# Prefetch of part of the output-projection weights during the latent-attention heads, with the input-normalisation prologue regrouped and several small loads reordered

A Trainium2 kernel in Tile, reviewed for correctness before it was run.

## The reference

~~~python
import math
import jax, jax.numpy as jnp
from jax import lax
import numpy as np
D_MODEL = 1024
BATCH = 1
SEQ = 1024
DEPTH = 1
SB_HEADS = 8
SB_HEAD_DIM = 64
SB_WIDTH = SB_HEADS * SB_HEAD_DIM
MLA_HEADS = 8
MLA_NOPE_DIM = 64
MLA_ROPE_DIM = 32
MLA_V_DIM = 64
MLA_Q_RANK = 384
MLA_KV_RANK = 256
MLA_WIDTH = MLA_HEADS * MLA_V_DIM
MLA_QK_DIM = MLA_NOPE_DIM + MLA_ROPE_DIM
Q_BLOCK = 128
ROPE_BASE = 10000.0
EPS = 1e-6
SPLITS = (SB_WIDTH, SB_WIDTH, SB_WIDTH, SB_WIDTH,
          MLA_Q_RANK, MLA_KV_RANK, MLA_ROPE_DIM, MLA_WIDTH,
          D_MODEL, D_MODEL)
IN_WIDTH = int(sum(SPLITS))
SPLIT_POINTS = tuple(int(v) for v in np.cumsum(SPLITS)[:-1])
kernel_name = "hybrid_stickbreaking_mla_adaln_block"
def rmsnorm(x, g):
    xf = x.astype(jnp.float32)
    y = xf * lax.rsqrt(jnp.mean(xf * xf, axis=-1, keepdims=True) + EPS)
    return (y * g.astype(jnp.float32)).astype(x.dtype)
def rope(x, positions):
    r = x.shape[-1]
    inv_freq = ROPE_BASE ** (-jnp.arange(0, r, 2, dtype=jnp.float32) / r)
    ang = positions.astype(jnp.float32)[:, :, None, None] * inv_freq
    cos, sin = jnp.cos(ang), jnp.sin(ang)
    xf = x.astype(jnp.float32)
    x1, x2 = xf[..., : r // 2], xf[..., r // 2:]
    return jnp.concatenate([x1 * cos - x2 * sin, x1 * sin + x2 * cos], axis=-1)
def to_blocks(t):
    b, h, s, d = t.shape
    return t.reshape(b, h, s // Q_BLOCK, Q_BLOCK, d).transpose(2, 0, 1, 3, 4)
def from_blocks(t):
    n, b, h, q, d = t.shape
    return t.transpose(1, 2, 0, 3, 4).reshape(b, h, n * q, d)
def stick_breaking_attention(q, k, v):
    s_len = k.shape[2]
    scale = 1.0 / math.sqrt(q.shape[-1])
    key_idx = jnp.arange(s_len)
    def block(args):
        qb, i = args
        z = jnp.einsum('bhqd,bhkd->bhqk', qb, k) * scale
        q_idx = i * Q_BLOCK + jnp.arange(Q_BLOCK)
        strict = key_idx[None, :] < q_idx[:, None]
        log_one_minus = jnp.where(strict, jax.nn.log_sigmoid(-z), 0.0)
        suffix = lax.cumsum(log_one_minus, axis=3, reverse=True) - log_one_minus
        w = jnp.where(strict, jnp.exp(jax.nn.log_sigmoid(z) + suffix), 0.0)
        return jnp.einsum('bhqk,bhkd->bhqd', w, v)
    n_blk = s_len // Q_BLOCK
    out = lax.map(block, (to_blocks(q), jnp.arange(n_blk)))
    return from_blocks(out)
def latent_attention(q_nope, q_pe, k_nope, k_pe, v):
    s_len = k_nope.shape[2]
    scale = 1.0 / math.sqrt(MLA_QK_DIM)
    key_idx = jnp.arange(s_len)
    def block(args):
        qn, qp, i = args
        sc = (jnp.einsum('bhqd,bhkd->bhqk', qn, k_nope)
              + jnp.einsum('bhqr,bkr->bhqk', qp, k_pe)) * scale
        q_idx = i * Q_BLOCK + jnp.arange(Q_BLOCK)
        causal = key_idx[None, :] <= q_idx[:, None]
        p = jax.nn.softmax(jnp.where(causal, sc, -jnp.inf), axis=-1)
        return jnp.einsum('bhqk,bhkd->bhqd', p, v)
    n_blk = s_len // Q_BLOCK
    out = lax.map(block, (to_blocks(q_nope), to_blocks(q_pe), jnp.arange(n_blk)))
    return from_blocks(out)
def split_heads(t, h):
    b, s, w = t.shape
    return t.reshape(b, s, h, w // h).transpose(0, 2, 1, 3)
def merge_heads(t):
    b, h, s, d = t.shape
    return t.transpose(0, 2, 1, 3).reshape(b, s, h * d)
def setup_inputs(seed: int = 0) -> dict:
    key = jax.random.key(seed)
    ks = jax.random.split(key, 16)
    f32 = jnp.float32
    def nrm(k, shape, fan_in, mult=1.0):
        return jax.random.normal(k, shape, f32) * (mult * fan_in ** -0.5)
    x = jax.random.normal(ks[0], (BATCH, SEQ, D_MODEL), f32)
    c = jax.random.normal(ks[1], (BATCH, D_MODEL), f32)
    positions = jnp.broadcast_to(jnp.arange(SEQ, dtype=jnp.int32), (BATCH, SEQ))
    w_ada = nrm(ks[2], (DEPTH, D_MODEL, 3 * D_MODEL), D_MODEL, 0.2)
    b_ada = jax.random.normal(ks[3], (DEPTH, 3 * D_MODEL), f32) * 0.02
    norm_gain = 1.0 + 0.02 * jax.random.normal(ks[4], (DEPTH, D_MODEL), f32)
    w_in = nrm(ks[5], (DEPTH, D_MODEL, IN_WIDTH), D_MODEL)
    q_norm_gain = 1.0 + 0.02 * jax.random.normal(ks[6], (DEPTH, MLA_Q_RANK), f32)
    w_uq = nrm(ks[7], (DEPTH, MLA_Q_RANK, MLA_HEADS * MLA_QK_DIM), MLA_Q_RANK)
    kv_norm_gain = 1.0 + 0.02 * jax.random.normal(ks[8], (DEPTH, MLA_KV_RANK), f32)
    w_ukv = nrm(ks[9], (DEPTH, MLA_KV_RANK, MLA_HEADS * (MLA_NOPE_DIM + MLA_V_DIM)), MLA_KV_RANK)
    w_branch_a = nrm(ks[10], (DEPTH, SB_WIDTH, D_MODEL), SB_WIDTH)
    w_branch_b = nrm(ks[11], (DEPTH, MLA_WIDTH, D_MODEL), MLA_WIDTH)
    w_out = nrm(ks[12], (DEPTH, D_MODEL, D_MODEL), D_MODEL)
    final_norm_gain = 1.0 + 0.02 * jax.random.normal(ks[13], (D_MODEL,), f32)
    return {"x": x, "c": c, "positions": positions, "w_ada": w_ada, "b_ada": b_ada,
            "norm_gain": norm_gain, "w_in": w_in, "q_norm_gain": q_norm_gain, "w_uq": w_uq,
            "kv_norm_gain": kv_norm_gain, "w_ukv": w_ukv, "w_branch_a": w_branch_a,
            "w_branch_b": w_branch_b, "w_out": w_out, "final_norm_gain": final_norm_gain}
def reference(x, c, positions, w_ada, b_ada, norm_gain, w_in, q_norm_gain, w_uq,
              kv_norm_gain, w_ukv, w_branch_a, w_branch_b, w_out, final_norm_gain):
    b, s, _ = x.shape
    f32 = jnp.float32
    for l in range(DEPTH):
        mod = c @ w_ada[l] + b_ada[l]
        shift, scale, gate = jnp.split(mod, 3, axis=-1)
        h = rmsnorm(x, norm_gain[l]) * (1.0 + scale[:, None, :]) + shift[:, None, :]
        proj = h @ w_in[l]
        (sb_q, sb_k, sb_v, sb_z, c_q, c_kv, k_rot, mla_z, g_a, g_b) = jnp.split(proj, SPLIT_POINTS, axis=-1)
        o_a = stick_breaking_attention(split_heads(sb_q, SB_HEADS).astype(f32),
                                       split_heads(sb_k, SB_HEADS).astype(f32),
                                       split_heads(sb_v, SB_HEADS).astype(f32))
        o_a = merge_heads(o_a).astype(x.dtype)
        y_a = (o_a * jax.nn.silu(sb_z)) @ w_branch_a[l]
        q = (rmsnorm(c_q, q_norm_gain[l]) @ w_uq[l]).reshape(b, s, MLA_HEADS, MLA_QK_DIM)
        q_nope = q[..., :MLA_NOPE_DIM].astype(f32)
        q_pe = rope(q[..., MLA_NOPE_DIM:], positions)
        kv = (rmsnorm(c_kv, kv_norm_gain[l]) @ w_ukv[l]).reshape(b, s, MLA_HEADS, MLA_NOPE_DIM + MLA_V_DIM)
        k_nope = kv[..., :MLA_NOPE_DIM].astype(f32)
        v_b = kv[..., MLA_NOPE_DIM:].astype(f32)
        k_pe = rope(k_rot[:, :, None, :], positions)[:, :, 0, :]
        o_b = latent_attention(q_nope.transpose(0, 2, 1, 3), q_pe.transpose(0, 2, 1, 3),
                               k_nope.transpose(0, 2, 1, 3), k_pe, v_b.transpose(0, 2, 1, 3))
        o_b = merge_heads(o_b).astype(x.dtype)
        y_b = (o_b * jax.nn.silu(mla_z)) @ w_branch_b[l]
        merged = jax.nn.sigmoid(g_a) * y_a + jax.nn.sigmoid(g_b) * y_b
        x = x + gate[:, None, :] * (merged @ w_out[l])
    return rmsnorm(x, final_norm_gain)
_drawn_inputs = setup_inputs
def setup_inputs(seed=0):
    import zlib
    import numpy as np
    out = dict(_drawn_inputs(seed))
    spreads = {}
    factors = {'b_ada': 8.0,
     'norm_gain': 8.0,
     'q_norm_gain': 8.0,
     'w_uq': 7.652,
     'kv_norm_gain': 8.0,
     'w_ukv': 3.111,
     'w_branch_b': 3.296,
     'final_norm_gain': 2.741}
    for name, (base, spread) in spreads.items():
        noise = np.random.default_rng([zlib.crc32(name.encode()), seed]).standard_normal(out[name].shape)
        drawn = base * np.exp(spread * noise) if base else spread * noise
        out[name] = __import__('jax').numpy.asarray(drawn.astype(out[name].dtype))
    for name, factor in factors.items():
        out[name] = (out[name] * factor).astype(out[name].dtype)
    return out
~~~

## The kernel before

This version passed the check below.

Parts that the change does not touch are left out, as marked.

~~~python
import itertools
import math
from contextlib import ExitStack
import concourse.bass as bass
import concourse.tile as tile
from concourse import mybir
from concourse._compat import with_exitstack
from concourse.masks import make_identity
F32 = mybir.dt.float32
F32R = mybir.dt.float32r
BF16 = mybir.dt.bfloat16
I32 = mybir.dt.int32
AF = mybir.ActivationFunctionType
ALU = mybir.AluOpType
PSUM = bass.MemoryType.PSUM
DRAM = bass.MemoryType.DRAM
P = 128
S = 1024
D = 1024
NT = S // P
KD = D // P
HEADS = 8
NPAIR = HEADS // 2
DH = 64
DR = 32
QKD = DH + DR
QR = 384
KVR = 256
COL_Q, COL_K, COL_V, COL_Z = 0, 512, 1024, 1536
COL_CQ = 2048
COL_CKV = COL_CQ + QR
COL_KR = COL_CKV + KVR
COL_MZ = COL_KR + DR
COL_GA = COL_MZ + 512
COL_GB = COL_GA + D
EPS = 1e-6
NEG = -1e30
ROPE_BASE = 10000.0
def hsl(hf):
    return slice(hf * 512, (hf + 1) * 512)
@with_exitstack
def hybrid_layer(ctx: ExitStack, tc: tile.TileContext, x, c, positions, w_ada, b_ada, norm_gain, w_in,
# ... lines 43 to 52 left out
    dram = ctx.enter_context(tc.tile_pool(name="dram", bufs=1, space=DRAM))
    base = ctx.enter_context(tc.tile_pool(name="base", bufs=1, side="left"))
    small = ctx.enter_context(tc.tile_pool(name="small", bufs=4, side="left"))
    PS = {}
    def psum_layout(**bufs):
# ... lines 58 to 60 left out
        PS["pool"] = PS["x"].enter_context(tc.tile_pool(name="psum", bufs=1, space=PSUM, reuse_waits="tile"))
        PS["bufs"] = bufs
    def ps_tile(tag):
        return PS["pool"].tile([P, 512], F32, tag=tag, name="ps_" + tag, bufs=PS["bufs"][tag])
    psum_layout(g=2, s=3, t=2, o=1)
    oa_d = [dram.tile([P, S], F32, name=f"oa_d{m}") for m in range(NPAIR)]
    mz_d = [dram.tile([P, S], F32, name=f"mz_d{m}") for m in range(NPAIR)]
    gate_d = dram.tile([1, D], F32, name="gate_d")
    ga_d = [dram.tile([P, S], F32, name=f"ga_d{m}") for m in range(KD)]
    gb_d = [dram.tile([P, S], F32, name=f"gb_d{m}") for m in range(KD)]
    def copy(eng, o, i):
        if eng == "a":
            nc.scalar.activation(o, i, AF.Copy)
        elif eng == "v":
            nc.vector.tensor_copy(out=o, in_=i)
        else:
            nc.gpsimd.tensor_scalar(out=o, in0=i, scalar1=1.0, scalar2=None, op0=ALU.mult)
    def rd(t):
        return t.bitcast(F32)
    def rest(eng, o, full, hi):
        (nc.vector if eng == "v" else nc.gpsimd).tensor_tensor(out=o, in0=full, in1=rd(hi), op=ALU.subtract)
    ident = base.tile([P, P], F32, name="ident")
    make_identity(nc, ident)
    ones_c = base.tile([P, 1], F32, name="ones_c")
    nc.gpsimd.memset(ones_c, 1.0)
    R_C, R_SH, R_SC, R_NG, R_QG, R_KG, NR = 0, 8, 16, 24, 32, 35, 37
    warm = base.tile([P, 1], F32, name="warm")
    vec = base.tile([NR, P], F32, name="vec")
    col = base.tile([P, NR], F32, name="col")
    scb1 = base.tile([P, 8], F32, name="scb1")
    pos_c = base.tile([P, 8], F32, name="pos_c")
    pos_i = base.tile([8, P], I32, name="pos_i")
    pos_f = pos_i.bitcast(F32)
    def load_vectors():
# ... lines 95 to 101 left out
        ps = ps_tile("t")
        nc.tensor.transpose(out=ps[:, 0:R_QG], in_=vec[0:R_QG], identity=ident[0:R_QG, 0:R_QG])
        nc.vector.tensor_copy(out=col[:, 0:R_QG], in_=ps[:, 0:R_QG])
        nc.vector.tensor_scalar(out=scb1, in0=col[:, R_SC:R_SC + 8], scalar1=1.0, scalar2=None, op0=ALU.add)
    def load_latent_gains():
        ps = ps_tile("t")
        nc.tensor.transpose(out=ps[:, 0:NR], in_=vec, identity=ident[0:NR, 0:NR])
        nc.vector.tensor_copy(out=col[:, R_QG:NR], in_=ps[:, R_QG:NR])
    def load_positions():
        ps = ps_tile("t")
        nc.tensor.transpose(out=ps[:, 0:8], in_=pos_f, identity=ident[0:8, 0:8])
        nc.vector.tensor_copy(out=pos_c, in_=ps[:, 0:8])
    cos_t = base.tile([P, NT, 16], F32, name="cos_t")
    sin_t = base.tile([P, NT, 16], F32, name="sin_t")
    import numpy as np
    inv = np.float32(ROPE_BASE) ** (-np.arange(0, DR, 2, dtype=np.float32) / np.float32(DR))
    inv_t = base.tile([P, 16], F32, name="inv_t")
    for f in range(16):
        nc.gpsimd.memset(inv_t[:, f:f + 1], float(inv[f]))
    def rope_tables(pool):
        eng = nc.vector
        n = [0]
        slots = pool.tile([P, 32, P], F32, name="rp", tag="wa", bufs=3)
        def new(keep):
            if keep is not None:
                return slots[:, keep]
            n[0] += 1
# ... lines 129 to 188 left out
        yield
        def poly_t2(cs):
            r = ts(t2, cs[0], ALU.mult)
            for cc in cs[1:]:
# ... lines 193 to 213 left out
    def newton(r, v, n):
        t = small.tile([P, n], F32, name="nt", tag="nt")
# ... lines 216 to 228 left out
    RW = dict(reuse_waits="tile")
    hp = ExitStack()
    hpool = hp.enter_context(tc.tile_pool(name="hpool", bufs=1, side="left"))
    stage = hp.enter_context(tc.tile_pool(name="stage", bufs=2, side="left"))
    def load_split(src, nk, hi, lo, he="v", le="p", raw=None, pool=None, cap=None):
        if raw is None:
            raw = pool.tile([P, cap or nk, P], F32, name="raw", tag="raw", bufs=2)[:, 0:nk]
# ... lines 236 to 238 left out
    class Job:
# ... lines 240 to 243 left out
        def prep(self):
            if self.w is None:
                hi = self.pool.tile([P, self.cap, P], F32R, name="whi", tag="whi", bufs=2)[:, 0:self.nk]
                lo = self.pool.tile([P, self.cap, P], F32R, name="wlo", tag="wlo", bufs=2)[:, 0:self.nk]
# ... lines 248 to 280 left out
    hh = [hpool.tile([P, S], F32R, name=f"hh{k}") for k in range(KD)]
    hl = [hpool.tile([P, S], F32R, name=f"hl{k}") for k in range(KD)]
# ... lines 283 to 285 left out
    def qk(name):
        return sbp.tile([P, S], F32R, name=name, tag="qk", bufs=9)
# ... lines 288 to 312 left out
    def load_v(m):
        st = pairs[m]
        st.v = sbp.tile([P, NT, 2, P], F32R, name=f"v{m}", tag="v", bufs=2)
        nc.sync.dma_start(out=rd(st.v), in_=v_d[:, :, m])
    def evac_z(m):
        st = pairs[m]
        def f(hf, ps):
            if hf == 0:
                st.zs = sbp.tile([P, S], F32, name=f"zs{m}", tag="zs", bufs=2)
# ... lines 322 to 325 left out
    def evac_mz(m):
        def f(hf, ps):
            t = evp.tile([P, 512], F32, name="ev", tag="ev")
# ... lines 329 to 332 left out
    def evac_g(dst):
        def f(hf, ps):
            t = evp.tile([P, 512], F32, name="ev", tag="ev")
# ... lines 336 to 342 left out
    v_d = dram.tile([P, NT, NPAIR, 2, P], F32, name="v_d")
    traced = nc.cur_bb.bb.instructions
    WA_PE = {0: (2, 3, 4), 1: (3, 7), 2: (3,), 4: (7,), 6: (7,)}
    PAIR_OF = [0, 1, 2, 2, 4, 4, 6, 6]
    last_of = {}
    def pin_engines(first):
        for i in list(traced[first:]):
            prev = last_of.get(i.engine)
            if prev is not None:
                tc.add_manual_dep(i, prev.name, mybir.DependencyInfo(mybir.DependencyClass.NoSync,
# ... lines 353 to 357 left out
    with tc.tile_pool(name="start", bufs=1, **RW, side="right") as st:
        was, accs, mods, w3r, w3, xts, vos, hts, pts, ssr = {}, {}, {}, {}, {}, {}, {}, {}, {}, {}
        WC = 512 + 2 * P
        for t in range(NT):
            if t < 4:
                xts[t] = st.tile([P, D], F32, name=f"x{t}")
            else:
                xts[t] = rd(stage.tile([P, KD, P], F32R, name=f"x{t}", tag="whi" if t < 6 else "wlo")).rearrange(
                    "p k n -> p (k n)")
        for k in range(KD):
            w3[k] = [st.tile([P, WC], F32R, name=f"w3{n}{k}") for n in "hl"]
        qk0 = stage.tile([P, 2, 512], F32, name="qk0", tag="raw")
# ... lines 370 to 373 left out
        def load_wa(k):
            was[k] = st.tile([P, 2, KD, 2 * P], F32, name="wa", tag="wa", bufs=3)[:, :, :, 0:width(k)]
            for k0 in (0, 4):
                for s in range(2):
                    load(out=was[k][:, s, k0:k0 + 4], in_=wada[:, k0:k0 + 4, s * D + k * P:s * D + k * P + width(k)])
        def load_x(t):
            load(out=xts[t], in_=xf[t * P:(t + 1) * P, :])
        def load_w(k):
            w3r[k] = st.tile([P, WC], F32, name="w3r", tag="w3r", bufs=3)
# ... lines 383 to 387 left out
        def split_w_lo(k):
            rest("v", w3[k][1], w3r[k], w3[k][0])
        def square(t):
            if t in (0, 2, 4, 6):
                ssr[t // 2] = [small.tile([P, 2], F32, name=n, tag=n) for n in ("ss", "r")]
            ss = ssr[t // 2][0]
            jk = stage.tile([P, KD, P], F32, name="jk", tag="raw")
            nc.scalar.activation(jk.rearrange("p k n -> p (k n)"), xts[t], AF.Square, accum_out=ss[:, t % 2:t % 2 + 1])
        def mean_sq(g):
            ss = ssr[g][0]
            nc.vector.tensor_scalar(out=ss, in0=ss, scalar1=1.0 / D, scalar2=EPS, op0=ALU.mult, op1=ALU.add)
        def root(g):
            nc.scalar.activation(ssr[g][1], ssr[g][0], AF.Sqrt)
        def inverse(g):
            ss, r = ssr[g]
            nc.vector.reciprocal(out=r, in_=r)
            newton(r, ss, 2)
        def scale_x(t, eng):
            r = ssr[t // 2][1][:, t % 2:t % 2 + 1]
            if eng == "a":
                nc.scalar.activation(xts[t], xts[t], AF.Copy, scale=r)
            else:
                (nc.vector if eng == "v" else nc.gpsimd).tensor_scalar(out=xts[t], in0=xts[t], scalar1=r, scalar2=None,
                                                                       op0=ALU.mult)
        accu = {}
        def mod_first(k):
            accs[k] = st.tile([P, 2, 2 * P], F32, name="acc", tag="acc", bufs=2)[:, :, 0:width(k)]
# ... lines 415 to 417 left out
            else:
                nc.scalar.activation(accs[k], wa[:, :, 0, :], AF.Copy, scale=c0)
        def mod_acc(k, a, b):
            for kk in range(a, b):
                if kk not in WA_PE.get(k, ()):
                    nc.vector.scalar_tensor_tensor(out=accs[k], in0=was[k][:, :, kk, :],
                                                   scalar=col[:, R_C + kk:R_C + kk + 1], in1=accs[k], op0=ALU.mult,
                                                   op1=ALU.add)
        def mod_kk(k):
            pts["m", k] = ps_tile("t")
            kks = WA_PE.get(k, ())
            for n, (kk, j, s) in enumerate(itertools.product(kks, range(width(k) // P), range(2))):
                nc.tensor.matmul(out=pts["m", k][:, 2 * j + s:2 * j + s + 1],
                                 lhsT=was[k][:, s, kk, j * P:(j + 1) * P], rhs=col[:, R_C + kk:R_C + kk + 1],
                                 start=n == 0, stop=False)
        def mod_sum(k):
            nj = width(k) // P
            for j, s in itertools.product(range(nj), range(2)):
                nc.tensor.matmul(out=pts["m", k][:, 2 * j + s:2 * j + s + 1], lhsT=accs[k][:, s, j * P:(j + 1) * P],
                                 rhs=ones_c, start=False, stop=s == 1 and j == nj - 1)
        def keep_warm(units):
            if 0 not in accu:
                accu[0] = [ps_tile(t) for t in "ggssso"]
# ... lines 441 to 444 left out
        def mod_out(k0):
            pm = pts["m", k0]
            for j in range(width(k0) // P):
                k = k0 + j
                ab = mods[k] = small.tile([P, 2], F32, name="ab", tag="ab", bufs=KD)
# ... lines 450 to 459 left out
        def h_hi(k, q, a=0, b=4):
            ab, cs = mods[k], slice(a * P, b * P)
            if a == 0:
                hts[k, q] = st.tile([P, 512], F32, name="ht", tag="ht", bufs=2)
            for o in (hh[k][:, q * 512 + a * P:q * 512 + b * P], hts[k, q][:, cs]):
                nc.scalar.activation(o, pts[k, q][:, cs], AF.Identity, bias=ab[:, 1:2], scale=ab[:, 0:1])
        def h_lo(k, q, a=0, b=4):
            hs = slice(q * 512 + a * P, q * 512 + b * P)
            rest("v", hl[k][:, hs], hts[k, q][:, a * P:b * P], hh[k][:, hs])
        def product(k, q, unit, term):
            if q not in accu:
                accu[q] = [ps_tile(t) for t in "ggssso"]
            w = w3[k][1 if term == 1 else 0]
            m = (hl if term == 2 else hh)[k]
            fl = dict(start=k == 0 and term == 0, stop=k == KD - 1 and term == 2)
            if unit < 4:
                tsl = slice((4 * q + unit) * P, (4 * q + unit + 1) * P)
                nc.tensor.matmul(out=accu[q][unit], lhsT=m[:, tsl], rhs=w[:, 0:512], **fl)
            else:
                c0 = 512 + (unit - 4) * P
                nc.tensor.matmul(out=accu[q][unit], lhsT=w[:, c0:c0 + P], rhs=m[:, hsl(q)], **fl)
        def by_term(k, q, term):
            for u in range(6):
# ... lines 483 to 487 left out
        def store_v(q, t, pool=st, tag="wa", bufs=3):
            if pool is st and t % 2 == 0:
                vos[0] = st.tile([P, 2, NPAIR, 2, P], F32R, name="vo", tag="wa", bufs=3)
            vo = vos[0][:, t % 2] if pool is st else pool.tile([P, NPAIR, 2, P], F32R, name="vo", tag=tag, bufs=bufs)
            split_v(vo, accu[q][t], "a")
            nc.sync.dma_start(out=v_d[:, 4 * q + t], in_=rd(vo))
        first = len(traced)
        load_vectors()
        for t in range(4):
# ... lines 497 to 502 left out
        load_w(2)
        square(0)
        square(1)
        mean_sq(0)
        root(0)
        inverse(0)
        scale_x(0, "p")
        square(2)
        square(3)
        scale_x(1, "v")
        mod_first(0)
        mod_acc(0, 1, 2)
        mean_sq(1)
        root(1)
        inverse(1)
        scale_x(2, "a")
        mod_acc(0, 2, 8)
        keep_warm(range(5))
        mod_kk(0)
        keep_warm(range(3))
        mod_sum(0)
        scale_x(3, "a")
# ... lines 525 to 527 left out
        turn(0, 0)
        keep_warm((4,))
        split_w_lo(0)
        h_hi(0, 0)
# ... lines 532 to 535 left out
        mod_first(1)
        mod_acc(1, 1, 4)
        h_lo(0, 0)
        mod_acc(1, 4, 8)
        split_w_hi(1)
        split_w_lo(1)
        LOADS = {1: ((load_w, 4), (load_w, 5), (load_wa, 6)), 2: ((load_w, 6), (load_x, 6), (load_x, 7)),
                 3: ((load_w, 7),)}
        for n in range(1, KD):
# ... lines 545 to 548 left out
            if PAIR_OF[n] == n:
                if n == 1:
                    mod_kk(n)
                mod_sum(n)
                mod_out(n)
            turn(n, 0)
            if n in (3, 5):
                mod_kk(n + 1)
            by_term(k, 0, 1)
            if n == 1:
                mod_kk(n + 1)
            if n in (1, 2, 4):
                mod_first(2 if n == 1 else n + 2)
                mod_acc(2 if n == 1 else n + 2, 1, 4)
            h_hi(n, 0)
            if n < KD - 1:
                split_w_hi(n + 1)
            by_term(k, 0, 2)
            if n == 6:
                for g in (2, 3):
                    mean_sq(g)
                    root(g)
            h_lo(n, 0)
            if n in (1, 3, 5):
                mod_acc(n + 1, 4, 8)
            if n == 6:
                inverse(2)
                scale_x(4, "p")
                scale_x(5, "v")
                inverse(3)
                scale_x(6, "a")
                scale_x(7, "v")
            if n < KD - 1:
                split_w_lo(n + 1)
            else:
                load_positions()
                load_latent_gains()
            if n in (3, 5):
                square(n + 1)
                square(n + 2)
        turn(0, 1)
        h_hi(0, 1)
# ... lines 591 to 602 left out
        turn(2, 1)
# ... lines 604 to 606 left out
        for k in range(1, KD):
            if k < KD - 1:
                for term in range(3):
                    by_term(k, 1, term)
                    if term == 0 and k + 2 < KD:
                        turn(k + 2, 1)
                        h_hi(k + 2, 1)
# ... lines 614 to 619 left out
    WT_BUFS = [6]
    evx = ExitStack()
    evp = evx.enter_context(tc.tile_pool(name="evp", bufs=2, **RW, side="right"))
    sbx = ExitStack()
    sbp = sbx.enter_context(tc.tile_pool(name="sbp", bufs=1, **RW, side="right"))
    anchor = [None]
    QE = "v"
    def weights_t(pool, w, i, wts):
        for j0 in range(0, i + 1, 4):
            nb = min(4, i + 1 - j0)
            pt = ps_tile("t")
            for b in range(nb):
                anchor[0] = nc.tensor.transpose(out=pt[:, b * P:(b + 1) * P], in_=w[:, (j0 + b) * P:(j0 + b + 1) * P],
                                                identity=ident)
            key = j0 // 4
            if key not in wts:
                wts[key] = (pool.tile([P, 4, 256], F32R, name="wth", tag="wt", bufs=WT_BUFS[0]),
                            pool.tile([P, 4, 256], F32R, name="wtl", tag="wt", bufs=WT_BUFS[0]))
# ... lines 638 to 642 left out
    def weighted_v(pool, odd, i, wts, vtile, zs, og, pool_add=False):
# ... lines 644 to 650 left out
        tmp = pool.tile([P, 256], F32, name="otmp", tag="otmp", bufs=2)
# ... lines 652 to 660 left out
    diag1 = sbp.tile([P, S], BF16, name="diag1")
# ... lines 662 to 664 left out
    def sb_scores(m, h, i):
        st = pairs[m]
        w = (i + 1) * P
        beta = sbp.tile([P, S], F32, name="beta", tag="sg", bufs=4)
        surv = sbp.tile([P, S], F32, name="surv", tag="sg", bufs=4)
# ... lines 670 to 683 left out
    def sb_pair(m):
        st = pairs[m]
        og = sbp.tile([P, S], F32, name=f"oga{m}", tag="og", bufs=1)
# ... lines 687 to 717 left out
    VLS = 21
    TAILF = 4
# ... lines 720 to 741 left out
    ones_r = base.tile([P, 1], F32R, name="ones_r")
    nc.vector.tensor_copy(out=ones_r, in_=ones_c)
    gsum = sbp.tile([P, D], F32, name="gsum")
    def gate_sum():
        wgs = {}
        def load_g(k):
            wgs[k] = sbp.tile([P, D], F32, name="wg", tag="wg", bufs=2)
# ... lines 749 to 763 left out
        gr = [sbp.tile([P, D], F32R, name=f"gr{i}", tag="wg", bufs=2) for i in range(2)]
# ... lines 765 to 768 left out
        for hf in range(2):
# ... lines 770 to 772 left out
            row = evp.tile([P, 512], F32, name="grow", tag="ev")[0:1]
# ... lines 774 to 793 left out
    lat = latx.enter_context(tc.tile_pool(name="lat", bufs=1, **RW, side="right"))
    ckv_h = lat.tile([P, 2, S], F32R, name="ckv_h")
    ckv_l = lat.tile([P, 2, S], F32R, name="ckv_l")
    cqx = ExitStack()
    cqp = cqx.enter_context(tc.tile_pool(name="cqp", bufs=1, **RW, side="right"))
    cq_h = cqp.tile([P, 3, S], F32R, name="cq_h")
    cq_l = cqp.tile([P, 3, S], F32R, name="cq_l")
    kpe = cqp.tile([2 * DR, S], F32R, name="kpe")
    kpe_h, kpe_l = kpe[0:DR], kpe[DR:2 * DR]
    rq = cqp.tile([P, NT], F32, name="rq")
    uqx = ExitStack()
    uqw = uqx.enter_context(tc.tile_pool(name="uqw", bufs=1, **RW, side="right"))
    wqh = uqw.tile([P, 3, 768], F32R, name="wqh")
    wql = uqw.tile([P, 3, 768], F32R, name="wql")
    def load_wuq(k):
        raw = stage.tile([P, KD, P], F32, name="raw", tag="raw").rearrange("p k n -> p (k n)")[:, 0:768]
# ... lines 810 to 814 left out
    with tc.tile_pool(name="latw", bufs=2, **RW, side="right") as lp:
        LCF = "024"
        wch = lp.tile([P, KD, 672], F32R, name="wch", bufs=1)
        wcl = lp.tile([P, KD, 672], F32R, name="wcl", bufs=1)
        for c0 in range(0, 672, P):
            wc = min(P, 672 - c0)
            raw = stage.tile([P, KD, P], F32, name="raw", tag="raw")
# ... lines 822 to 826 left out
        inv_w = lp.tile([P, 2], F32, name="inv_w", bufs=1)
# ... lines 828 to 846 left out
        for t in range(NT):
# ... lines 848 to 856 left out
            ss = small.tile([P, 2], F32, name="ssl", tag="ssl")
            cn = lp.tile([P, 672], F32, name="cn", tag="cn")
            nc.scalar.activation(cn[:, 0:384], pq[:, 0:384], AF.Square, accum_out=ss[:, 0:1])
            nc.scalar.activation(cn[:, 384:640], pk[:, 0:256], AF.Square, accum_out=ss[:, 1:2])
            v = small.tile([P, 2], F32, name="vl", tag="vl")
            nc.vector.tensor_tensor(out=v, in0=ss, in1=inv_w, op=ALU.mult)
            nc.vector.tensor_scalar(out=v, in0=v, scalar1=EPS, scalar2=None, op0=ALU.add)
            r = small.tile([P, 2], F32, name="rl", tag="rl")
# ... lines 865 to 869 left out
            kr = lp.tile([P, 64], F32, name="kr", tag="kr", bufs=1)
# ... lines 871 to 882 left out
    up = upx.enter_context(tc.tile_pool(name="uqs", bufs=1, **RW, side="right"))
    oop = ctx.enter_context(tc.tile_pool(name="oop", bufs=1, side="left", **RW))
    def o_tiles(name):
        return [[oop.tile([P, S], F32R, name=f"{name}{n}{m}", tag="oo", bufs=8) for m in range(NPAIR)] for n in range(2)]
    mlax = ExitStack()
    mla = mlax.enter_context(tc.tile_pool(name="mla", bufs=1, **RW, side="left"))
    q_d = dram.tile([P, NT, HEADS * QKD], F32, name="q_d")
    kt = [mla.tile([QKD, 2, S], F32R, name=f"kt{b}") for b in range(2)]
    cmask = mla.tile([P, 512], F32, name="cmask")
# ... lines 892 to 894 left out
    SCALE = 1.0 / math.sqrt(QKD)
    LAG, OGB, YSTEPS, AVL, KVI, QI = 4, 2, 104, 3, 4, 4
    CH = 1
    AVP = 7
    SPR = 5
    SP2 = 7
    OGE = "p"
    UQF, UQE = [int(c) for c in "56"], 0
    rs_d = [dram.tile([NT, P], F32, name=f"rs_d{h}") for h in range(HEADS)]
    oa_t = o_tiles("oa")
    ya_d = [dram.tile([P, S], F32, name=f"ya_d{m}") for m in range(KD)]
    LOA = "pv"
    LOB = "pp"
    def load_o(src, dst, n, LO):
        for m in range(n):
            for hf in range(2):
                s = hsl(hf)
                t = oop.tile([P, 512], F32, name="oraw", tag="gl", bufs=2)
# ... lines 913 to 915 left out
    def evac_ya(m):
        def f(hf, ps):
            s = hsl(hf)
            g = oop.tile([P, 512], F32, name="gl", tag="gl", bufs=2)
# ... lines 920 to 929 left out
    URB = 7
    KVT = "tot"
    k_d = dram.tile([P, NPAIR - 1, 2, S], F32, name="k_d")
    vb_d = dram.tile([P, NT, NPAIR - 1, 2, P], F32, name="vb_d")
    wk, wv = [[up.tile([P, 2, 512], F32R, name=f"w{nm}{n}") for n in "hl"] for nm in "kv"]
    for k in range(2):
        raw = up.tile([P, S], F32, name="ur", tag="ur", bufs=URB)
# ... lines 937 to 944 left out
    def kv_unit(kind, m, hf):
# ... lines 946 to 961 left out
        elif kind == "k":
            kk = up.tile([P, 2, 512], F32R, name="kk", tag="ur", bufs=URB)
# ... lines 964 to 966 left out
        else:
# ... lines 968 to 971 left out
            vo = up.tile([P, NPAIR - 1, 2, P], F32R, name="vv", tag="ur", bufs=URB)
# ... lines 973 to 986 left out
    def head_kv(h):
        st = hd[h]
        st.k = kt[h % 2][:, 0], kt[h % 2][:, 1]
        st.v = mla.tile([P, NT, P], F32R, name="vb", tag="vb", bufs=2)
# ... lines 991 to 996 left out
    KVQ = [int(c) for c in "01232222"]
    for t in range(NT):
# ... lines 999 to 1005 left out
        qn = up.tile([P, HEADS * QKD], F32, name="qn", tag="qn", bufs=4)
        for b in range(2):
            nc.scalar.activation(qn[:, b * 384:(b + 1) * 384], pq[b][:, 0:384], AF.Copy, scale=rq[:, t:t + 1])
        qv = qn.rearrange("p (h d) -> p h d", d=QKD)
        x1, x2 = qv[:, :, DH:DH + 16], qv[:, :, DH + 16:QKD]
        cb = cos_t[:, t:t + 1, :].broadcast_to([P, HEADS, 16])
        sb = sin_t[:, t:t + 1, :].broadcast_to([P, HEADS, 16])
        rt = up.tile([P, 4, HEADS, 16], F32, name="rt", tag="rt", bufs=2)
        for n, (a, b) in enumerate(((x1, cb), (x2, sb), (x1, sb), (x2, cb))):
            nc.vector.tensor_tensor(out=rt[:, n], in0=a, in1=b, op=ALU.mult)
        nc.vector.tensor_tensor(out=x1, in0=rt[:, 0], in1=rt[:, 1], op=ALU.subtract)
        nc.vector.tensor_tensor(out=x2, in0=rt[:, 2], in1=rt[:, 3], op=ALU.add)
        nc.sync.dma_start(out=q_d[:, t], in_=qn)
        advance(kvg, KVQ[t])
        if t in UQF:
            advance(filler, 1)
        if t > 3:
            b, n = divmod(t - 4, 2)
            copy("ap"[b], kt[b][DH:QKD, n], rd((kpe_h, kpe_l)[n]))
    advance(kvg, 100)
    advance(filler, UQE)
    if 1:
        tc.keep_in_program_order(nc.scalar.activation(warm, ones_c, AF.Exp))
    upx.close()
    uqx.close()
# ... lines 1031 to 1033 left out
    obp = ctx.enter_context(tc.tile_pool(name="obp", bufs=1, side="right", **RW))
    ob_t = [[obp.tile([P, S], F32R, name=f"ob{n}{m}") for m in range(NPAIR)] for n in range(2)]
    mwx = ExitStack()
    mw = mwx.enter_context(tc.tile_pool(name="mw", bufs=1, **RW, side="left"))
    def head_q(h):
        st = hd[h]
        qh = mw.tile([QKD, S], F32R, name="qh", tag="qt", bufs=4)
        ql = mw.tile([QKD, S], F32R, name="ql", tag="qt", bufs=4)
        st.q = (qh, ql)
        qn = mw.tile([P, NT, QKD], F32, name="qn", tag="qn", bufs=2)
        nc.sync.dma_start(out=qn, in_=q_d[:, :, h * QKD:(h + 1) * QKD])
        for hf in range(2):
            pt = ps_tile("t")
            for t in range(4):
                nc.tensor.transpose(out=pt[0:QKD, t * P:(t + 1) * P], in_=qn[:, 4 * hf + t], identity=ident)
            if QE == "v":
                copy("a", qh[:, hsl(hf)], pt[0:QKD])
                rest("v", ql[:, hsl(hf)], pt[0:QKD], qh[:, hsl(hf)])
            else:
                ft = mla.tile([P, 512], F32, name="ft", tag="vtb", bufs=2)
                copy("a", ft[0:QKD], pt[0:QKD])
                copy("p", qh[:, hsl(hf)], ft[0:QKD])
                rest("p", ql[:, hsl(hf)], ft[0:QKD], qh[:, hsl(hf)])
    def mla_scores(h, i):
        st = hd[h]
        w = (i + 1) * P
        sc = mw.tile([P, S], F32, name="sc", tag="sc", bufs=LAG + 2)
        mx = small.tile([P, 2], F32, name="mx", tag="mx")
        qc = slice(i * P, (i + 1) * P)
        (qh, ql), (kh, kl) = st.q, st.k
        chunks = list(range(0, w, 512))
        for n, c0 in enumerate(chunks):
            wc = min(512, w - c0)
            diag = c0 + wc == w
            ps = ps_tile("s")
            cs = slice(c0, c0 + wc)
            nc.tensor.matmul(out=ps[:, 0:wc], lhsT=qh[:, qc], rhs=kh[:, cs], start=True, stop=False)
            nc.tensor.matmul(out=ps[:, 0:wc], lhsT=qh[:, qc], rhs=kl[:, cs], start=False, stop=False)
            anchor[0] = nc.tensor.matmul(out=ps[:, 0:wc], lhsT=ql[:, qc], rhs=kh[:, cs], start=False, stop=True)
            nc.vector.tensor_tensor_reduce(out=sc[:, cs], in0=ps[:, 0:wc],
                                           in1=cmask[:, 512 - wc:512] if diag else cmask[:, 0:1].broadcast_to([P, wc]),
                                           scale=-SCALE, scalar=mx[:, n - 1:n] if n and CH else 3e38, op0=ALU.add, op1=ALU.min,
                                           accum_out=mx[:, n:n + 1])
        if len(chunks) == 2 and not CH:
            nc.vector.tensor_tensor(out=mx[:, 0:1], in0=mx[:, 0:1], in1=mx[:, 1:2], op=ALU.min)
        if i == 0:
            st.rs = small.tile([P, NT], F32, name="rs", tag="rs", bufs=3)
        rs = st.rs[:, i:i + 1]
        nc.scalar.activation(sc[:, 0:w], sc[:, 0:w], AF.Exp, bias=mx[:, len(chunks) - 1:len(chunks)] if CH else mx[:, 0:1], scale=-1.0,
                             accum_out=rs)
        return sc
    def spread_sums(h, i0, n):
        st = hd[h]
        iv = slice(i0, i0 + n)
        nc.vector.reciprocal(out=st.rs[:, iv], in_=st.rs[:, iv])
        pt = ps_tile("t")
        nc.tensor.transpose(out=pt[0:n, 0:P], in_=st.rs[:, iv], identity=ident)
        rt = small.tile([NT, P], F32, name="rst", tag="rst", bufs=2)
        copy("a", rt[0:n], pt[0:n, 0:P])
        nc.sync.dma_start(out=rs_d[h][iv], in_=rt[0:n])
        nc.sync.dma_start(out=st.rb[(h % 2) * 64:(h % 2) * 64 + 64, i0 * P:(i0 + n) * P],
                          in_=rs_d[h][iv].rearrange("(a i) p -> a (i p)", a=1).broadcast_to([64, n * P]))
    def mla_heads():
        psum_layout(**dict(zip("gsto", (int(v) for v in "2231"))))
        todo, avs = [], []
        ogs = {}
        WT_BUFS[0] = 8
        def fin(item):
            h, i, sc = item
            key = (h, i // 2)
            wts = live.setdefault(key, {})
            weights_t(mw, sc, i, wts)
            if i == SPR and h < HEADS - 1:
                spread_sums(h, 0, NT)
            if h == HEADS - 1 and i == 1:
                spread_sums(h, 0, NT // 2)
            if h == HEADS - 1 and i == SP2:
                spread_sums(h, NT // 2, NT // 2)
            if i % 2:
# ... lines 1113 to 1138 left out
        for h in range(HEADS):
            if h % 2 == 0:
                zs = mw.tile([P, S], F32, name="zsb", tag="zsb", bufs=1)
                nc.sync.dma_start(out=zs, in_=mz_d[h // 2])
                hd[h].rb = hd[h + 1].rb = mw.tile([P, S], F32, name="rb", tag="rb", bufs=1)
                ogs[h // 2] = (mw.tile([P, S], F32, name="ogb", tag="ogb", bufs=OGB), zs)
            for i in range(NT):
                if i == KVI and 0 < h < HEADS - 1:
                    head_kv(h + 1)
                if i == QI and h + 1 < HEADS:
                    head_q(h + 1)
                todo.append((h, i, mla_scores(h, i)))
                yield
                pump()
                if len(todo) > LAG:
                    fin(todo.pop(0))
                    yield
        while todo:
            pump()
            fin(todo.pop(0))
            yield
        while avs:
            pump()
    step, done, total = 0, 0, 2 * len(yajobs) - len(UQF) - UQE
    FP = [int(v) for v in "1 1 5 7 33 36 43 91 103 123 124 132 132".split()]
    IA = 110
    heads = mla_heads()
    while True:
        if not advance(heads, 1):
            break
        step += 1
        want = sum(step >= v for v in FP) if FP else min(total, total * step // YSTEPS)
        if want > done:
            if step >= IA:
                with tc.issue_after(anchor[0].ins):
                    advance(filler, want - done)
            else:
# ... lines 1176 to 1180 left out
    fin = ctx.enter_context(tc.tile_pool(name="fin", bufs=1, side="left", **RW))
    mg = o_tiles("mg")
    for n in range(2):
        mg[n] += [fin.tile([P, S], F32R, name=f"mg{n}{m}") for m in range(NPAIR, KD)]
    def evac_yb(m):
        def f(hf, ps):
            s = hsl(hf)
            g = fin.tile([P, 512], F32, name="gbl", tag="ld", bufs=12)
            y = fin.tile([P, 512], F32, name="yal", tag="ld", bufs=12)
            nc.sync.dma_start(out=g, in_=gb_d[m][:, s])
            nc.sync.dma_start(out=y, in_=ya_d[m][:, s])
            nc.vector.tensor_tensor(out=g, in0=ps, in1=g, op=ALU.mult)
            nc.vector.tensor_tensor(out=y, in0=y, in1=g, op=ALU.add)
            copy("a", mg[0][m][:, s], y)
            rest("v", mg[1][m][:, s], y, mg[0][m][:, s])
        return f
    wos = []
    YBT = "gg,ts,ts"
    def load_wo():
        for hf in range(2):
            hi, lo = [fin.tile([P, KD, 512], F32R, name=f"wo{n}{hf}") for n in "hl"]
            wos.append((hi, lo))
            for k in range(KD):
                raw = fin.tile([P, 512], F32, name="rawo", tag="rawo", bufs=4)
                nc.sync.dma_start(out=raw, in_=wo[:, k, hsl(hf)])
                copy("a", hi[:, k], raw)
                rest("v", lo[:, k], raw, hi[:, k])
                yield
    ybjobs = []
    for m in range(KD):
        ybjobs.append(Job(oop, wbb[:, :, m * P:(m + 1) * P], NPAIR, ob_t, evac_yb(m), he="a", le="v",
                          tags=YBT.split(",")[m % 3]))
    filler = run_jobs(ybjobs)
    loader = load_wo()
    for n in range(16):
        advance(filler, 1)
        if n % 2 == 0:
            advance(loader, 1)
    gate = fin.tile([P, D], F32, name="gate")
    fgain = fin.tile([P, D], F32, name="fgain")
    nc.sync.dma_start(out=gate, in_=gate_d.broadcast_to([P, D]))
    nc.sync.dma_start(out=fgain, in_=final_norm_gain.unsqueeze(0).broadcast_to([P, D]))
    class Row:
        def __init__(self, t):
            self.t, self.x, self.y, self.n = t, [None] * 2, [None] * 2, 0
            self.ss = small.tile([P, 3], F32, name="ssf", tag="ssf")
            self.acc = small.tile([P, 1], F32, name="accf", tag="accf")
        def part(self, hf, c0, wc, tag):
            tsl, n = slice(self.t * P, (self.t + 1) * P), self.n
            if self.x[hf] is None:
                self.x[hf] = fin.tile([P, 512], F32, name="xr", tag="ld", bufs=12)
                self.y[hf] = fin.tile([P, 512], F32, name="yr", tag="ld", bufs=12)
                nc.sync.dma_start(out=self.x[hf], in_=xf[tsl, hsl(hf)])
            hi, lo = wos[hf]
            cs, gs = slice(c0, c0 + wc), slice(hf * 512 + c0, hf * 512 + c0 + wc)
            ps = ps_tile(tag)
            for k in range(KD):
                for i, (m, w) in enumerate(((mg[0], hi), (mg[0], lo), (mg[1], hi))):
                    nc.tensor.matmul(out=ps[:, 0:wc], lhsT=m[k][:, tsl], rhs=w[:, k, cs],
                                     start=k == 0 and i == 0, stop=k == KD - 1 and i == 2)
            xv, yv = self.x[hf][:, cs], self.y[hf][:, cs]
            nc.vector.tensor_tensor(out=yv, in0=ps[:, 0:wc], in1=gate[:, gs], op=ALU.mult)
            self.added = nc.vector.tensor_tensor(out=xv, in0=xv, in1=yv, op=ALU.add)
            self.squared = nc.scalar.activation(yv, xv, AF.Square, accum_out=self.ss[:, n:n + 1])
            nc.gpsimd.tensor_tensor(out=xv, in0=xv, in1=fgain[:, gs], op=ALU.mult)
            if n == 0:
                nc.vector.tensor_scalar(out=self.acc, in0=self.ss[:, 0:1], scalar1=1.0 / D, scalar2=EPS, op0=ALU.mult,
                                        op1=ALU.add)
            else:
                nc.vector.scalar_tensor_tensor(out=self.acc, in0=self.ss[:, n:n + 1], scalar=1.0 / D, in1=self.acc,
                                               op0=ALU.mult, op1=ALU.add)
            self.n += 1
        def close(self):
            tsl, acc = slice(self.t * P, (self.t + 1) * P), self.acc
            r = small.tile([P, 1], F32, name="rf", tag="rf")
            nt = small.tile([P, 1], F32, name="nf", tag="nf")
            nc.scalar.activation(r, acc, AF.Sqrt)
            nc.vector.reciprocal(out=r, in_=r)
            nc.vector.scalar_tensor_tensor(out=nt, in0=r, scalar=acc, in1=r, op0=ALU.mult, op1=ALU.mult)
            nc.vector.tensor_scalar(out=nt, in0=nt, scalar1=-0.5, scalar2=1.5, op0=ALU.mult, op1=ALU.add)
            for hf in range(2):
                nc.vector.tensor_scalar(out=self.y[hf], in0=self.x[hf], scalar1=r, scalar2=nt, op0=ALU.mult,
                                        op1=ALU.mult)
                nc.sync.dma_start(out=of[tsl, hsl(hf)], in_=self.y[hf])
    tags = itertools.cycle("sgt")
    rows = [Row(t) for t in range(4)]
# ... lines 1267 to 1278 left out
_INS = ["x", "c", "positions", "w_ada", "b_ada", "norm_gain", "w_in", "q_norm_gain", "w_uq", "kv_norm_gain", "w_ukv",
        "w_branch_a", "w_branch_b", "w_out", "final_norm_gain"]
def kernel(**inputs):
# ... lines 1282 to 1286 left out
    for name in _INS:
        a = np.ascontiguousarray(inputs[name])
        arrays["in_" + name] = a
        args.append(nc.dram_tensor("in_" + name, a.shape, mybir.dt.from_np(a.dtype), kind="ExternalInput").ap())
    o = nc.dram_tensor("out_0", (1, S, D), F32, kind="ExternalOutput").ap()
# ... lines 1292 to 1296 left out
~~~

## The change

The change shortens the two ends of the kernel. At the start, the row statistics are handled four rows at a time, half of the first squares move to the vector engine, and warm-up matmuls run while the small vectors are still loading. Near the end, three of the eight chunks of the first half of `w_out` are loaded and split into high and low parts during the last attention head, in a small pool of their own. The final stage then loads five chunks instead of eight for that half, and the gate and gain loads queue behind the last branch loads.

~~~diff
--- before.py
+++ after.py
@@ -90,16 +90,17 @@
     scb1 = base.tile([P, 8], F32, name="scb1")
     pos_c = base.tile([P, 8], F32, name="pos_c")
     pos_i = base.tile([8, P], I32, name="pos_i")
     pos_f = pos_i.bitcast(F32)
-    def load_vectors():
+    def load_vectors(before):
         nc.scalar.dma_start(out=vec[R_C:R_C + 8], in_=c.rearrange("a (k p) -> (a k) p", p=P))
         nc.scalar.dma_start(out=vec[R_SH:R_SH + 16], in_=b_ada[:, 0:2 * D].rearrange("a (k p) -> (a k) p", p=P))
         nc.scalar.dma_start(out=vec[R_NG:R_NG + 8], in_=norm_gain.rearrange("a (k p) -> (a k) p", p=P))
         nc.scalar.activation(warm, ones_c, AF.Sqrt)
         nc.scalar.dma_start(out=pos_i, in_=positions.rearrange("a (k p) -> (a k) p", p=P))
         nc.scalar.dma_start(out=vec[R_QG:R_QG + 3], in_=q_norm_gain.rearrange("a (k p) -> (a k) p", p=P))
         nc.scalar.dma_start(out=vec[R_KG:R_KG + 2], in_=kv_norm_gain.rearrange("a (k p) -> (a k) p", p=P))
+        before()
         ps = ps_tile("t")
         nc.tensor.transpose(out=ps[:, 0:R_QG], in_=vec[0:R_QG], identity=ident[0:R_QG, 0:R_QG])
         nc.vector.tensor_copy(out=col[:, 0:R_QG], in_=ps[:, 0:R_QG])
         nc.vector.tensor_scalar(out=scb1, in0=col[:, R_SC:R_SC + 8], scalar1=1.0, scalar2=None, op0=ALU.add)
@@ -386,25 +387,30 @@
         def split_w_hi(k):
             copy("a", w3[k][0], w3r[k])
         def split_w_lo(k):
             rest("v", w3[k][1], w3r[k], w3[k][0])
-        def square(t):
-            if t in (0, 2, 4, 6):
-                ssr[t // 2] = [small.tile([P, 2], F32, name=n, tag=n) for n in ("ss", "r")]
-            ss = ssr[t // 2][0]
-            jk = stage.tile([P, KD, P], F32, name="jk", tag="raw")
-            nc.scalar.activation(jk.rearrange("p k n -> p (k n)"), xts[t], AF.Square, accum_out=ss[:, t % 2:t % 2 + 1])
+        def square(t, eng="a"):
+            g = t // 4
+            if g not in ssr:
+                ssr[g] = [small.tile([P, 4], F32, name=n, tag=n) for n in ("ss", "r")]
+            out = ssr[g][0][:, t % 4:t % 4 + 1]
+            jk = stage.tile([P, KD, P], F32, name="jk", tag="raw").rearrange("p k n -> p (k n)")
+            if eng == "a":
+                nc.scalar.activation(jk, xts[t], AF.Square, accum_out=out)
+            else:
+                nc.vector.tensor_tensor_reduce(out=jk, in0=xts[t], in1=xts[t], scale=1.0, scalar=0.0, op0=ALU.mult,
+                                               op1=ALU.add, accum_out=out)
         def mean_sq(g):
             ss = ssr[g][0]
             nc.vector.tensor_scalar(out=ss, in0=ss, scalar1=1.0 / D, scalar2=EPS, op0=ALU.mult, op1=ALU.add)
         def root(g):
             nc.scalar.activation(ssr[g][1], ssr[g][0], AF.Sqrt)
         def inverse(g):
             ss, r = ssr[g]
             nc.vector.reciprocal(out=r, in_=r)
-            newton(r, ss, 2)
+            newton(r, ss, 4)
         def scale_x(t, eng):
-            r = ssr[t // 2][1][:, t % 2:t % 2 + 1]
+            r = ssr[t // 4][1][:, t % 4:t % 4 + 1]
             if eng == "a":
                 nc.scalar.activation(xts[t], xts[t], AF.Copy, scale=r)
             else:
                 (nc.vector if eng == "v" else nc.gpsimd).tensor_scalar(out=xts[t], in0=xts[t], scalar1=r, scalar2=None,
@@ -491,9 +497,9 @@
             vo = vos[0][:, t % 2] if pool is st else pool.tile([P, NPAIR, 2, P], F32R, name="vo", tag=tag, bufs=bufs)
             split_v(vo, accu[q][t], "a")
             nc.sync.dma_start(out=v_d[:, 4 * q + t], in_=rd(vo))
         first = len(traced)
-        load_vectors()
+        load_vectors(lambda: keep_warm(range(2)))
         for t in range(4):
             load_x(t)
         load_wa(0)
         load_w(0)
@@ -501,28 +507,24 @@
         load_w(1)
         load_wa(2)
         load_w(2)
         square(0)
-        square(1)
+        square(1, "v")
+        square(2)
+        square(3, "v")
         mean_sq(0)
         root(0)
         inverse(0)
         scale_x(0, "p")
-        square(2)
-        square(3)
         scale_x(1, "v")
+        scale_x(2, "a")
+        scale_x(3, "a")
+        keep_warm(range(3))
+        mod_kk(0)
+        keep_warm(range(1))
         mod_first(0)
-        mod_acc(0, 1, 2)
-        mean_sq(1)
-        root(1)
-        inverse(1)
-        scale_x(2, "a")
-        mod_acc(0, 2, 8)
-        keep_warm(range(5))
-        mod_kk(0)
-        keep_warm(range(3))
+        mod_acc(0, 1, 8)
         mod_sum(0)
-        scale_x(3, "a")
         mod_out(0)
         nc.vector.tensor_copy(out=pos_f, in_=pos_i)
         split_w_hi(0)
         turn(0, 0)
@@ -564,26 +566,21 @@
             if n < KD - 1:
                 split_w_hi(n + 1)
             by_term(k, 0, 2)
             if n == 6:
-                for g in (2, 3):
-                    mean_sq(g)
-                    root(g)
+                mean_sq(1)
+                root(1)
             h_lo(n, 0)
             if n in (1, 3, 5):
                 mod_acc(n + 1, 4, 8)
             if n == 6:
-                inverse(2)
+                inverse(1)
                 scale_x(4, "p")
                 scale_x(5, "v")
-                inverse(3)
                 scale_x(6, "a")
                 scale_x(7, "v")
             if n < KD - 1:
                 split_w_lo(n + 1)
-            else:
-                load_positions()
-                load_latent_gains()
             if n in (3, 5):
                 square(n + 1)
                 square(n + 2)
         turn(0, 1)
@@ -599,8 +596,10 @@
         for u, e in ((4, "v"), (5, "a")):
             by_unit(7, 0, (u,))
             copy(e, qk0[:, u - 4], accu[0][u])
         by_unit(0, 1, range(6))
+        load_positions()
+        load_latent_gains()
         turn(2, 1)
         h_hi(2, 1)
         h_lo(2, 1)
         rope = rope_tables(st)
@@ -1032,17 +1031,25 @@
     latx.close()
     evx.close()
     obp = ctx.enter_context(tc.tile_pool(name="obp", bufs=1, side="right", **RW))
     ob_t = [[obp.tile([P, S], F32R, name=f"ob{n}{m}") for m in range(NPAIR)] for n in range(2)]
+    NPRE = 3
+    wop = ctx.enter_context(tc.tile_pool(name="wop", bufs=1, side="right", **RW))
+    wo_pre = [wop.tile([P, NPRE, 512], F32R, name=f"wop{n}") for n in "hl"]
+    def split_wo(raw, k, hf, hi, lo):
+        nc.sync.dma_start(out=raw, in_=wo[:, k, hsl(hf)])
+        copy("a", hi, raw)
+        rest("v", lo, raw, hi)
     mwx = ExitStack()
     mw = mwx.enter_context(tc.tile_pool(name="mw", bufs=1, **RW, side="left"))
+    pinned = {}
     def head_q(h):
         st = hd[h]
         qh = mw.tile([QKD, S], F32R, name="qh", tag="qt", bufs=4)
         ql = mw.tile([QKD, S], F32R, name="ql", tag="qt", bufs=4)
         st.q = (qh, ql)
         qn = mw.tile([P, NT, QKD], F32, name="qn", tag="qn", bufs=2)
-        nc.sync.dma_start(out=qn, in_=q_d[:, :, h * QKD:(h + 1) * QKD])
+        pinned["sp"] = nc.sync.dma_start(out=qn, in_=q_d[:, :, h * QKD:(h + 1) * QKD])
         for hf in range(2):
             pt = ps_tile("t")
             for t in range(4):
                 nc.tensor.transpose(out=pt[0:QKD, t * P:(t + 1) * P], in_=qn[:, 4 * hf + t], identity=ident)
@@ -1069,18 +1076,18 @@
             cs = slice(c0, c0 + wc)
             nc.tensor.matmul(out=ps[:, 0:wc], lhsT=qh[:, qc], rhs=kh[:, cs], start=True, stop=False)
             nc.tensor.matmul(out=ps[:, 0:wc], lhsT=qh[:, qc], rhs=kl[:, cs], start=False, stop=False)
             anchor[0] = nc.tensor.matmul(out=ps[:, 0:wc], lhsT=ql[:, qc], rhs=kh[:, cs], start=False, stop=True)
-            nc.vector.tensor_tensor_reduce(out=sc[:, cs], in0=ps[:, 0:wc],
+            pinned["v"] = nc.vector.tensor_tensor_reduce(out=sc[:, cs], in0=ps[:, 0:wc],
                                            in1=cmask[:, 512 - wc:512] if diag else cmask[:, 0:1].broadcast_to([P, wc]),
                                            scale=-SCALE, scalar=mx[:, n - 1:n] if n and CH else 3e38, op0=ALU.add, op1=ALU.min,
                                            accum_out=mx[:, n:n + 1])
         if len(chunks) == 2 and not CH:
             nc.vector.tensor_tensor(out=mx[:, 0:1], in0=mx[:, 0:1], in1=mx[:, 1:2], op=ALU.min)
         if i == 0:
             st.rs = small.tile([P, NT], F32, name="rs", tag="rs", bufs=3)
         rs = st.rs[:, i:i + 1]
-        nc.scalar.activation(sc[:, 0:w], sc[:, 0:w], AF.Exp, bias=mx[:, len(chunks) - 1:len(chunks)] if CH else mx[:, 0:1], scale=-1.0,
+        pinned["a"] = nc.scalar.activation(sc[:, 0:w], sc[:, 0:w], AF.Exp, bias=mx[:, len(chunks) - 1:len(chunks)] if CH else mx[:, 0:1], scale=-1.0,
                              accum_out=rs)
         return sc
     def spread_sums(h, i0, n):
         st = hd[h]
@@ -1161,13 +1168,18 @@
             pump()
     step, done, total = 0, 0, 2 * len(yajobs) - len(UQF) - UQE
     FP = [int(v) for v in "1 1 5 7 33 36 43 91 103 123 124 132 132".split()]
     IA = 110
+    WPS = [112, 117, 122]
     heads = mla_heads()
     while True:
         if not advance(heads, 1):
             break
         step += 1
+        if step in WPS:
+            k = WPS.index(step)
+            with tc.issue_after(pinned["sp"].ins), tc.issue_after(pinned["a"].ins), tc.issue_after(pinned["v"].ins):
+                split_wo(oop.tile([P, 512], F32, name="rawp", tag="gl", bufs=2), k, 0, wo_pre[0][:, k], wo_pre[1][:, k])
         want = sum(step >= v for v in FP) if FP else min(total, total * step // YSTEPS)
         if want > done:
             if step >= IA:
                 with tc.issue_after(anchor[0].ins):
@@ -1181,15 +1193,16 @@
     fin = ctx.enter_context(tc.tile_pool(name="fin", bufs=1, side="left", **RW))
     mg = o_tiles("mg")
     for n in range(2):
         mg[n] += [fin.tile([P, S], F32R, name=f"mg{n}{m}") for m in range(NPAIR, KD)]
+    yloads = []
     def evac_yb(m):
         def f(hf, ps):
             s = hsl(hf)
             g = fin.tile([P, 512], F32, name="gbl", tag="ld", bufs=12)
             y = fin.tile([P, 512], F32, name="yal", tag="ld", bufs=12)
             nc.sync.dma_start(out=g, in_=gb_d[m][:, s])
-            nc.sync.dma_start(out=y, in_=ya_d[m][:, s])
+            yloads.append(nc.sync.dma_start(out=y, in_=ya_d[m][:, s]))
             nc.vector.tensor_tensor(out=g, in0=ps, in1=g, op=ALU.mult)
             nc.vector.tensor_tensor(out=y, in0=y, in1=g, op=ALU.add)
             copy("a", mg[0][m][:, s], y)
             rest("v", mg[1][m][:, s], y, mg[0][m][:, s])
@@ -1197,15 +1210,13 @@
     wos = []
     YBT = "gg,ts,ts"
     def load_wo():
         for hf in range(2):
-            hi, lo = [fin.tile([P, KD, 512], F32R, name=f"wo{n}{hf}") for n in "hl"]
-            wos.append((hi, lo))
-            for k in range(KD):
-                raw = fin.tile([P, 512], F32, name="rawo", tag="rawo", bufs=4)
-                nc.sync.dma_start(out=raw, in_=wo[:, k, hsl(hf)])
-                copy("a", hi[:, k], raw)
-                rest("v", lo[:, k], raw, hi[:, k])
+            k0 = NPRE if hf == 0 else 0
+            tiles = [fin.tile([P, KD - k0, 512], F32R, name=f"wo{n}{hf}") for n in "hl"]
+            wos.append([[wo_pre[n][:, k] if k < k0 else tiles[n][:, k - k0] for k in range(KD)] for n in range(2)])
+            for k in range(k0, KD):
+                split_wo(fin.tile([P, 512], F32, name="rawo", tag="rawo", bufs=4), k, hf, wos[hf][0][k], wos[hf][1][k])
                 yield
     ybjobs = []
     for m in range(KD):
         ybjobs.append(Job(oop, wbb[:, :, m * P:(m + 1) * P], NPAIR, ob_t, evac_yb(m), he="a", le="v",
@@ -1213,14 +1224,15 @@
     filler = run_jobs(ybjobs)
     loader = load_wo()
     for n in range(16):
         advance(filler, 1)
-        if n % 2 == 0:
+        if n % 3 == 0 and n < 15:
             advance(loader, 1)
     gate = fin.tile([P, D], F32, name="gate")
     fgain = fin.tile([P, D], F32, name="fgain")
-    nc.sync.dma_start(out=gate, in_=gate_d.broadcast_to([P, D]))
-    nc.sync.dma_start(out=fgain, in_=final_norm_gain.unsqueeze(0).broadcast_to([P, D]))
+    with tc.issue_after(yloads[-1].ins):
+        nc.sync.dma_start(out=gate, in_=gate_d.broadcast_to([P, D]))
+        nc.sync.dma_start(out=fgain, in_=final_norm_gain.unsqueeze(0).broadcast_to([P, D]))
     class Row:
         def __init__(self, t):
             self.t, self.x, self.y, self.n = t, [None] * 2, [None] * 2, 0
             self.ss = small.tile([P, 3], F32, name="ssf", tag="ssf")
@@ -1235,9 +1247,9 @@
             cs, gs = slice(c0, c0 + wc), slice(hf * 512 + c0, hf * 512 + c0 + wc)
             ps = ps_tile(tag)
             for k in range(KD):
                 for i, (m, w) in enumerate(((mg[0], hi), (mg[0], lo), (mg[1], hi))):
-                    nc.tensor.matmul(out=ps[:, 0:wc], lhsT=m[k][:, tsl], rhs=w[:, k, cs],
+                    nc.tensor.matmul(out=ps[:, 0:wc], lhsT=m[k][:, tsl], rhs=w[k][:, cs],
                                      start=k == 0 and i == 0, stop=k == KD - 1 and i == 2)
             xv, yv = self.x[hf][:, cs], self.y[hf][:, cs]
             nc.vector.tensor_tensor(out=yv, in0=ps[:, 0:wc], in1=gate[:, gs], op=ALU.mult)
             self.added = nc.vector.tensor_tensor(out=xv, in0=xv, in1=yv, op=ALU.add)
~~~

## The check

The check is the build for the chip, then a run in the instruction-level simulator with its race detector on. The run must end, and the outputs must be finite and agree with the reference within bounds. The ways it can end:

A. it passes
B. a data race: two accesses to the same memory (SBUF, PSUM or DRAM) that nothing orders, a PSUM bank conflict among them
C. a semaphore race: a wait that different increments can meet, or an increment or clear that is not ordered with a wait and can change what the wait sees
D. deadlock or hang: instructions wait on each other for ever, whether the build finds the cycle, the simulator stops, or the run times out
E. NaN or inf turns up in an output or on the way
F. wrong values: finite, but they differ from the reference by more than the check allows
G. a read of memory that was never written or still holds another tile's data, or an access out of bounds
H. the build refuses the kernel: no space, an operand or instruction that the hardware rules do not allow, or a check of the builder such as low-precision accumulation
I. the chip stops the program with an error

## The review, before the run

**SBUF space (least trusted).** `wop` adds 2 × 3 × 512 × 4 B = 12 KiB per partition while the attention pools are live.
- Left side, counted from the visible tiles: `base` and `small` about 5.7 KiB, `oop` 48 (`oo` 32, `gl` 4, job weights 12), `mla` 26.
- `mw` is 96: `qt` 16, `qn` 6, `sc` 24, `wt` 32, `otmp` 2, `zsb` 4, `rb` 4, `ogb` 8.
- Right side: `obp` 32. The old total is about 207.7 KiB and the new one about 219.7.
- The Trainium skill's page on SBUF gives 224 KiB active and about 208 usable after descriptor scratch. The start phase of the passing version already needs about 222.7: `st` 129, `hpool` 64, `stage` 24, plus 5.7. The builder's limit here must therefore be at least that.
- The new total fits unless a hidden `mw` or `mla` tile exceeds a few KiB. The final phase is unchanged at about 221.7, because `fin` gives up the 12 KiB that `wop` takes.

**Are all of `wo_pre` written?** `mla_heads` yields 64 times after scores, 60 times after `fin` inside the loop and 4 times while draining, so 128 steps. `WPS = [112, 117, 122]` are all reached, once each, for k = 0, 1, 2. `load_wo` starts at `k0 = NPRE` for half 0 only. `wos[hf]` is now a list per k, and `rhs=w[k][:, cs]` matches it.

**Loader counts.** The old loop advanced 8 times, to the end of half 0. The new condition holds at n = 0, 3, 6, 9, 12. Those 5 advances cover k = 3..7 and also end half 0. The hidden tail still has 8 steps left for half 1.

**Slots of `gl`.** `rawp` shares two 2 KiB slots with `evac_ya`. Its users are the SP load, the ACT copy and the DVE subtract. All `issue_after` edges point at instructions already traced, so they agree with program order. `pinned["sp"]` is by then the q load of head 7. The NoSync edges remove no data dependency that Tile tracks.

**Row statistics.** `ssr[t // 4]` holds four columns. Squares 0..3 are traced before `mean_sq(0)`. Squares 4 and 5 come at n = 3 and 6 and 7 at n = 5, before `mean_sq(1)` at n = 6. `newton(r, ss, 4)` and `scale_x` use the same grouping. ACT writes columns 0 and 2 and DVE columns 1 and 3, and Tile orders the read after both.

**`tensor_tensor_reduce`.** `mla_scores` shows its form: op0, scale, then op1 seeded by `scalar`. With mult, 1.0, add and 0.0 it yields the fp32 sum of squares. The two `raw` slots serve `jk`; `qk0` is first written much later.

**PSUM at the start.** `keep_warm(range(2))` writes the two `g` banks before the first transpose. Unit 4 may now be written before unit 3, but three `s` slots serve three tiles. `product` restarts each unit with `start=k == 0 and term == 0`, which overwrites the warm-up values. `mod_kk(0)` opens its group in a `t` bank that the warm-up does not touch.

The operand of `keep_warm` is not shown. It is now called before `load_x` and `load_wa`, so it must be a constant such as `ident`. If it were `was[0]` or `xts`, the build would stop or unwritten data would be read.

**Moved transposes.** `load_positions` and `load_latent_gains` still precede `rope_tables(st)` and the latent stage. Each `t` tile is read out at once by a DVE copy. `turn(2, 1)` already needed a free slot at that point, so two slots suffice.

**Gate loads.** `yloads` is filled by the 16 filler steps before `yloads[-1]` is used. Both loads are on SP, the engine of that instruction.

**Numerics.** The high/low split and the three matmul terms are unchanged.

Chances: A 80%, B 3%, C 1%, D 4%, E 1%, F 2%, G 3%, H 6%, I 0%.

Forecast: A

## The result

The version passed the check. It also gave the right result on a Trainium2 chip.

## Which parts matter

Each of these was run through the same check:

- the change without its part at lines 1201 to 1239 (from `hi, lo = [fin.tile([P, KD, 512], F32R, name=f"wo{n}{hf}") for n in "hl`) of the kernel before: was refused by the build ("ValueError: Not enough space for pool "fin" with 136 kb per partition, max_allocated=0 in MemoryType.SB. There was 125.25 kb per partition left /   Pool allocated at kernel.py:1193 /   line 1306, in kernel: hybrid_layer(tc, *args, o)")

## Why

The version passed the build, the race detector, the value comparison and a chip run. The one partial run bears on SBUF space.

**Space in the last phase.** `wop` is entered on `ctx`, so its 2 × 3 × 512 × 4 B = 12 KiB per partition stay reserved to the end. With the old `load_wo` kept, the build refused "fin" at 136 kb against 125.25 kb left. The visible tiles give that 136:
- `mg` 32, `ld` 24, four `wo` tiles 64, `rawo` 8, `gate` and `fgain` 8.

The new line `tiles = [fin.tile([P, KD - k0, 512], ...` makes half 0 five chunks: 20 KiB instead of 32. So `fin` falls to 124 and fits with 1.25 KiB to spare. Adding the 12 KiB of `wop` back gives about 137.25 of room for 136 before the change, about the same margin. Shortening the loop while leaving the tiles at `KD` chunks would have been refused in the same way. `NPRE = 4` should balance equally in `fin`, but it needs a fourth step in `WPS` and costs 4 KiB more during attention, where the review's estimate of 219.7 leaves no sure room for it (not run).

**Every chunk written once, before use.** `mla_heads` yields 64 + 60 + 4 = 128 times. From the fifth score on, score number j (from 0) ends step 2j − 3 and the `fin` call after it (for score j − 4) ends step 2j − 2. Head 7 starts at j = 56, step 109. Steps 112, 117 and 122 therefore all fall in head 7 and write k = 0, 1, 2. `k0 = NPRE if hf == 0 else 0` starts the rest at 3. A value in `WPS` above 128 would have left a chunk of `wo_pre` unwritten, and the matmuls would have read bytes that nothing wrote for that tile (not run).

**Edges and slots.** `pinned["sp"]` was last set by `head_q(7)`, called at h = 6, i = 4, before step 112. `pinned["a"]` and `pinned["v"]` come from scores already traced. Each edge points backwards in code order and only fixes the order on one engine. Tile still orders load, copy and subtract on `rawp`, and the reuse of the two `gl` slots.

**Loader pacing.** `if n % 3 == 0 and n < 15` is true five times, which is exactly k = 3 to 7.

**Row statistics.** `g = t // 4` is used in `square` and matched in `scale_x`. `mean_sq(0)` follows squares 0 to 3. `mean_sq(1)`, at n = 6, follows squares 4 to 7, made at n = 3 and n = 5. Leaving `t // 2` in `scale_x` would have met a missing key at t = 2, because `ssr[1]` is first made by `square(4)`. Leaving `newton(r, ss, 2)` would mismatch the four-column tiles (neither run).

**Vector-engine square.** op0 `mult`, scale 1.0, op1 `add` with seed 0.0 gives a sum of squares. The passing comparison supports this reading.

**Warm-up in PSUM.** `keep_warm(range(2))` writes accumulators that `product` later restarts with `start=k == 0 and term == 0`. Stale sums cannot survive.

**Moved transposes.** `load_positions()` still precedes `rope_tables(st)`, whose body, mostly left out, is the likely reader of `pos_c`. Each of the two `t` tiles is copied out directly.

**Not settled.** No run shows how much room is left in the attention phase, only that it was accepted. The body of `keep_warm` is left out, so its operand is known to be safe only from the pass. Nothing shows whether the `issue_after` edges are needed, or whether any time was gained.

## On a chip

The result also states a right answer on a Trainium2 chip, so for this version a chip result agrees with the simulator's. Speed is: the shown results give no timing for either version.

## The review in hindsight

The forecast was right. The deciding step was the sentence that `fin` "gives up the 12 KiB that `wop` takes", joined with the check that `load_wo` starts at `k0 = NPRE` and that five advances end half 0. The partial run agrees with that balance: 136 needed with the old loader, 125.25 available, a shortage of 10.75 that the 12 KiB covers.

There is one real flaw of weight. The review put the space doubt mainly on the attention phase, where its total rested on hidden tiles, and passed over the last phase in one sentence. The last phase is where the visible tiles can be added exactly: `fin` is 136 before and 124 after. The shown margin there is 1.25 KiB. The estimate of about 221.7 for that phase plus this margin gives about 223, which agrees with the limit the review inferred from the start phase.

The step count of 128 and the `ssr` grouping held. The doubt about the operand of `keep_warm` was fairly marked as resting on code that is left out.

## What to carry to other kernels

When a change adds a pool that lives to the end of the kernel, add up each later pool again and find the lines that give the space back. Here the prefetch pool and the shorter `wo` tiles are one change: with the first and without the second, the build refuses `fin`. When part of a load loop moves elsewhere, count that the two index ranges join with no gap and that the paced advances match the new length.
